# A change to a kernel

A Trainium2 kernel in Tile. Each change is traced through the code before it is run; then its result is given, and at the end why.

## The inputs

From the reference program:

~~~python
D_MODEL = 1024
BATCH = 1
SEQ = 512
DEPTH = 1
GRID_W = 64
D_MIX = 256
N_BRANCH = 4
EPS = 1e-6
HY_ORDER = 2
HY_SHORT = 3
HY_BANDS = 16
HY_EMB = 2 * HY_BANDS + 1
HY_FFN = 64
HY_TARGET = 1e-2
HY_FAST_DECAY = 0.3
HY_SLOW_DECAY = 1.5
FN_GROUPS = 4
MLA_HEADS = 4
MLA_NOPE = 64
MLA_ROPE = 32
MLA_V = 64
MLA_Q_RANK = 256
MLA_KV_RANK = 128
ROPE_THETA = 10000.0
Q_BLOCK = 128
NA_HEADS = 4
NA_HEAD_DIM = D_MIX // NA_HEADS
NA_WIN_R = 8
NA_WIN_C = 16
N_EXPERTS = 16
EC_CAPACITY_FACTOR = 2
D_FF_EXPERT = 1024
PLE_DIM = 256
HY_COLS = 3 * D_MIX
FN_COLS = D_MIX
NA_COLS = 3 * D_MIX
GATE_COLS = N_BRANCH * D_MODEL
IN_SIZES = (HY_COLS, FN_COLS, MLA_Q_RANK, MLA_KV_RANK, MLA_ROPE, NA_COLS, GATE_COLS)
IN_COLS = sum(IN_SIZES)
kernel_name = "hybrid_hyena_fnet_mla_natten_ec_moe_encoder"
~~~

The reference program's inputs, by name, type and shape:

~~~text
x: float32 [1, 512, 1024]
p: float32 [1, 1, 512, 256]
norm1_g: float32 [1, 1024]
w_in: float32 [1, 1024, 6304]
b_gate: float32 [1, 4096]
hy_conv_w: float32 [1, 3, 768]
hy_conv_b: float32 [1, 768]
hf_w1: float32 [1, 33, 64]
hf_b1: float32 [1, 64]
hf_freq: float32 [1, 2, 64]
hf_w2: float32 [1, 64, 64]
hf_b2: float32 [1, 64]
hf_w3: float32 [1, 64, 1024]
hy_skip: float32 [1, 2, 256]
q_norm_g: float32 [1, 256]
w_uq: float32 [1, 256, 384]
kv_norm_g: float32 [1, 128]
w_ukv: float32 [1, 128, 512]
rpb: float32 [1, 4, 15, 31]
w_br: float32 [1, 4, 256, 1024]
w_out: float32 [1, 1024, 1024]
norm2_g: float32 [1, 1024]
w_router: float32 [1, 1024, 16]
w_e_gate: float32 [1, 16, 1024, 1024]
w_e_up: float32 [1, 16, 1024, 1024]
w_e_down: float32 [1, 16, 1024, 1024]
norm3_g: float32 [1, 1024]
w_ple_gate: float32 [1, 1024, 1024]
w_ple_proj: float32 [1, 256, 1024]
final_g: float32 [1024]
~~~

## The kernel

This version passes the check below. Parts that the changes do not touch are left out, as marked.

~~~python
import math
from contextlib import ExitStack, contextmanager
import numpy as np
import concourse.bass as bass
from concourse import mybir
F32 = mybir.dt.float32
F32R = mybir.dt.float32r
I32 = mybir.dt.int32
U32 = mybir.dt.uint32
AF = mybir.ActivationFunctionType
ALU = mybir.AluOpType
AX = mybir.AxisListType
PSUM = bass.MemoryType.PSUM
DRAM = bass.MemoryType.DRAM
D = 1024
T = 512
R, C = 8, 64
NE, CAP = 16, 64
EPS = 1e-6
NEG = -1.0e30
TWO_PI_1 = 6.28125
TWO_PI_2 = float(np.float32(2 * math.pi - 6.28125))
TWO_PI_3 = float(np.float32(2 * math.pi - 6.28125 - float(np.float32(2 * math.pi - 6.28125))))
MAGIC = 12582912.0
PI_CLAMP = 3.1415925
TP = np.arange(T)
NAT = (TP % R) * C + TP // R
PAR = np.array([r * C + 2 * c2 + par for par in range(2) for c2 in range(32) for r in range(8)])
NW = 18
BIG = 10
HEAP = 26
MB = 11
EP = 9
NP = 14
LP = 100
FN = (2, 4)
XW = (0, 3)
SQP = (0, 2)
LB, LS, LC = 100, 0, 100
JOBS = {0: [("b", LB, 1), ("b", LB, 2)], 1: [("s", LS, 0), ("b", LB, 3)], 2: [("c", LC, 0)], 3: [("s", LS, 1)], 4: [("c", LC, 1)], 5: [("s", LS, 2)], 6: [("c", LC, 2)], 7: [("s", LS, 3)], 8: [("c", LC, 3)], 9: [("s", LS, 4)], 10: [("c", LC, 4)], 11: [("s", LS, 5)], 12: [("c", LC, 5)], 13: [("s", LS, 6)], }
KS = 4
SOLO = (14, 15)
TPOOL = 1
NB0 = 1
SM = {}
def _smalls_layout():
    off = 0
    for name, n in (("g1", 8), ("bg", 32), ("cw0", 6), ("cw1", 6), ("cw2", 6), ("cb", 6), ("sk", 4), ("qg", 2),
                    ("kg", 1), ("g3", 8), ("g2", 8), ("fr0", 1), ("fr1", 1), ("fb1", 1), ("fb2", 1)):
        SM[name] = (off, n)
        off += n
    return off
NSM = _smalls_layout()
def shape_constants():
# ... lines 55 to 78 left out
    c["c_rope"] = np.stack([np.tile(co, (4, 1)), np.tile(si, (4, 1))], axis=1)
    t01 = np.linspace(0.0, 1.0, T, dtype=f32)
    bands = np.linspace(1e-4, 15, 16, dtype=f32)
    za = ((f32(2.0 * math.pi) * np.arange(T, dtype=f32))[:, None] * bands).astype(f32) / f32(T)
    z = np.concatenate([t01[:, None], np.cos(za.astype(np.float64)), -np.sin(za.astype(np.float64))], axis=1)
    c["c_z"] = z[PAR].T
    mx, mn = math.log(1e-2) / 0.3, math.log(1e-2) / 1.5
    dl = np.abs(np.linspace(mn, mx, 256, dtype=f32))
    win = np.exp(-(t01[:, None] * dl).astype(np.float64))
    wb = win.copy()
    wb[0] = 0.0
    c["c_win"] = np.stack([win, wb], axis=1)[PAR].reshape(4, 128, 512).transpose(1, 0, 2)
    q = np.arange(128)
    cl, rq = q // 8, q % 8
    masks = []
    for typ, c0, k0, nk in ((0, 0, 0, 24), (1, 16, 8, 32), (2, 48, 40, 24)):
        cq = c0 + cl
        cs = np.clip(cq - 8, 0, 48)
        ck = k0 + np.arange(nk)
        ok = (ck[None, :] >= cs[:, None]) & (ck[None, :] < cs[:, None] + 16)
        masks.append(np.repeat(np.where(ok, 0.0, NEG), 8, axis=1))
    c["c_mask"] = np.concatenate(masks, axis=1)
    c["c_id"] = np.eye(128)
    c["c_rev"] = np.kron(np.eye(2), np.eye(64)[::-1])
    c["c_nat"] = np.tile(NAT[None, :], (128, 1))
    return {k: np.ascontiguousarray(v, dtype=np.float32) for k, v in c.items()}
def layouts(inp):
    a = {k: np.asarray(v) for k, v in inp.items()}
    x = a["x"][0]
    o = {"x": x}
    o["xT"] = x[NAT].T.reshape(8, 128, T).transpose(1, 0, 2)
    w = a["w_in"][0]
    cols = list(range(0, 768)) + list(range(768, 1024)) + list(range(1024, 1280)) + list(range(1280, 1408))
    pe = np.arange(1408, 1440)
    sw = np.concatenate([pe[16:], pe[:16]])
    cols += list(pe) + list(sw) + list(pe) + list(sw)
    cols += list(range(1440, 2208)) + list(range(2208, 6304))
    wt = w[:, cols].reshape(8, 128, 50, 128).transpose(2, 1, 0, 3).reshape(50, 128, 1024)
    o["w_in"] = wt
    o["w_br"] = a["w_br"][0].reshape(4, 2, 128, 8, 128).transpose(0, 3, 2, 1, 4).reshape(32, 128, 256)
    wuq = a["w_uq"][0].reshape(256, 4, 96)
    nope = wuq[:, :, :64].reshape(256, 256)
    pe = wuq[:, :, 64:]
    pes = np.concatenate([pe[:, :, 16:], pe[:, :, :16]], axis=2)
    wq = np.concatenate([nope, pe.reshape(256, 128), pes.reshape(256, 128)], axis=1)
    o["w_uq"] = wq.reshape(2, 128, 512).transpose(1, 0, 2)
    wkv = a["w_ukv"][0].reshape(128, 4, 128)
    o["w_ukv"] = np.concatenate([wkv[:, :, :64].reshape(128, 256), wkv[:, :, 64:].reshape(128, 256)], axis=1)
    rp = a["rpb"][0]
    pad = np.zeros((4, 15 * 31 + 128), np.float32)
    pad[:, 64:64 + 465] = rp.reshape(4, 465)
    q = np.arange(128)
    cl, rq = q // 8, q % 8
    m, rk = np.arange(32), np.arange(8)
    idx = 64 + (rk[None, None, :] - rq[:, None, None] + 7) * 31 + (m[None, :, None] + 7 - cl[:, None, None])
    o["rpb"] = pad[:, idx].transpose(1, 0, 2, 3).reshape(128, 4, 256)
    o["w_out"] = a["w_out"][0].reshape(4, 2, 128, 2, 512).transpose(3, 0, 2, 1, 4).reshape(8, 128, 1024)
    sm = np.zeros((128, NSM), np.float32)
    def put(name, v):
        off, n = SM[name]
        v = np.asarray(v).reshape(n, -1).T
        sm[:v.shape[0], off:off + n] = v
    put("g1", a["norm1_g"][0])
    put("bg", a["b_gate"][0])
    for i in range(3):
        put(f"cw{i}", a["hy_conv_w"][0, i])
    put("cb", a["hy_conv_b"][0])
    put("sk", a["hy_skip"][0])
    put("qg", a["q_norm_g"][0])
    put("kg", a["kv_norm_g"][0])
    put("g3", a["norm3_g"][0])
    put("g2", a["norm2_g"][0])
    put("fr0", a["hf_freq"][0, 0])
    put("fr1", a["hf_freq"][0, 1])
    put("fb1", a["hf_b1"][0])
    put("fb2", a["hf_b2"][0])
    o["sm"] = sm
    o["hf_w1"] = a["hf_w1"][0]
    o["hf_w2"] = a["hf_w2"][0]
    o["hf_w3"] = a["hf_w3"][0]
    o["g2b"] = a["norm2_g"]
    o["gfb"] = a["final_g"][None]
    o["p"] = a["p"][0, 0]
    o["w_router"] = a["w_router"][0].reshape(8, 128, 16).transpose(1, 0, 2)
    o["w_e_gate"] = a["w_e_gate"][0]
    o["w_e_up"] = a["w_e_up"][0]
    o["w_e_down"] = a["w_e_down"][0]
    o["w_ple_gate"] = a["w_ple_gate"][0].reshape(8, 128, 1024)
    o["w_ple_proj"] = a["w_ple_proj"][0].reshape(2, 128, 1024)
    o["pT"] = a["p"][0, 0][NAT].T.reshape(2, 128, T).transpose(1, 0, 2)
    o = {k: np.ascontiguousarray(v) for k, v in o.items()}
    o.update(shape_constants())
    return o
def body(tc, nc, A, out, dbg=None, stop=None):
    with ExitStack() as ctx:
        _body(ctx, tc, nc, A, out, dbg or {}, stop)
def _body(ctx, tc, nc, A, out, dbg, stop):
    act, dve, pool, pe, sp = nc.scalar, nc.vector, nc.gpsimd, nc.tensor, nc.sync
    def tap(name, ap, idx=None):
        if name in dbg:
            sp.dma_start(dbg[name] if idx is None else dbg[name][idx], ap)
    p0 = ctx.enter_context(tc.tile_pool(name="p0", bufs=1))
    dram = ctx.enter_context(tc.tile_pool(name="dram", bufs=1, space=DRAM))
    psum = ctx.enter_context(tc.tile_pool(name="psum", bufs=1, space=PSUM))
    NBANK = {"mm": 2, "pj": 1, "y": 1, "b": 2, "t": 2}
    def ps(tag):
        return psum.tile([128, 512], F32, name=f"ps_{tag}", tag=tag, bufs=NBANK[tag])
    sm = p0.tile([128, NSM], F32, name="sm")
    act.dma_start(sm, A["sm"])
    ident = p0.tile([128, 128], F32, name="ident")
    ones = p0.tile([128, 1], F32, name="ones")
    dve.memset(ones, 1.0)
    rfil = p0.tile([128, 4], F32, name="rfil")
    tiny = ctx.enter_context(tc.tile_pool(name="tiny", bufs=1))
    rbs = p0.tile([128, 512], F32, name="rbs")
    def S(name, i=0):
        o, n = SM[name]
        return sm[:, o + i:o + i + 1]
    hbg = p0.tile([128, 32], F32, name="hbg")
    dve.tensor_scalar(hbg, sm[:, SM["bg"][0]:SM["bg"][0] + 32], 0.5, None, op0=ALU.mult)
    def small(n, tag, dt=F32, bufs=8):
        return tiny.tile([128, 16], dt, name=tag, tag=tag, bufs=bufs)[:, :n]
    def rows(ap, b):
        return bass.AP(tensor=ap.tensor, offset=ap.offset + b * 16 * D, ap=[[D, 16], [C * D, 8], [1, D]])
    def rstd(v, scale, out=None, tag="r"):
        n = v.shape[1]
        ve = small(n, tag + "v", bufs=2)
        dve.tensor_scalar(ve, v, scale, EPS, op0=ALU.mult, op1=ALU.add)
        i = small(n, tag + "i", I32, bufs=2)
        dve.tensor_scalar(i, ve.bitcast(I32), 1, None, op0=ALU.arith_shift_right)
        dve.tensor_scalar(i, i, -1.0, 1597463007.0, op0=ALU.mult, op1=ALU.add)
        y = i.bitcast(F32)
        t = small(n, tag + "t", bufs=2)
        for it in range(3):
            dve.tensor_mul(t, y, y)
            dve.scalar_tensor_tensor(t, t, -0.5, ve, op0=ALU.mult, op1=ALU.mult)
            if it == 2:
                y2 = out if out is not None else small(n, tag + "o", bufs=2)
            else:
                y2 = y
            dve.scalar_tensor_tensor(y2, t, 1.5, y, op0=ALU.add, op1=ALU.mult)
            y = y2
        return y
    def row_bcast(r, tag="b"):
        p = ps(tag)
        for b in range(4):
            pe.matmul(p[:, b * 128:(b + 1) * 128], r[:, b:b + 1].to_broadcast([128, 128]), ident,
                      start=True, stop=True)
        return p
    ring = ctx.enter_context(tc.tile_pool(name="ring", bufs=6))
    mpool = ctx.enter_context(tc.tile_pool(name="mp", bufs=1))
    def MT(name, dt=F32):
        return mpool.tile([128, 512], dt, name=name, tag="m", bufs=MB)
    def YT(name, dt=F32R):
        return mpool.tile([128, 512], dt, name=name, tag="y", bufs=8)
    ctxL = ctx.enter_context(ExitStack())
    ctxR = ctx.enter_context(ExitStack())
    hpool = ctxL.enter_context(tc.tile_pool(name="hT", bufs=1))
    wsp = ctxL.enter_context(tc.tile_pool(name="wsplit", bufs=2))
    gp = ctxL.enter_context(tc.tile_pool(name="gp", bufs=1))
    rb = ctxL.enter_context(tc.tile_pool(name="rb", bufs=4))
    ctxB = ctxR.enter_context(ExitStack())
    pin = ctxB.enter_context(tc.tile_pool(name="pin", bufs=8, side="right"))
    heap = ctxB.enter_context(tc.tile_pool(name="heap", bufs=HEAP, side="right"))
    def H(name, dt=F32):
        return heap.tile([128, 512], dt, name=name, tag="h")
    def PIN(name):
        return pin.tile([128, 512], F32, name=name, tag="p")
    def U_():
        return gp.tile([128, 528], F32, name="U", tag="U", bufs=2)
    wq = {}
    def wload(key, src):
        t = ring.tile([128, 1024], F32, name="w", tag="w")
        sp.dma_start(t, src)
        wq[key] = t
    def wsplit(key):
        raw = wq.pop(key)
        hi = wsp.tile([128, 1024], F32R, name="whi", tag="whi")
        act.copy(hi, raw)
        lo = wsp.tile([128, 1024], F32R, name="wlo", tag="wlo")
        dve.tensor_sub(lo, raw, hi.bitcast(F32))
        return hi, lo
    def split(name, v, alloc=H, eng=dve):
        n, w = v.shape
        hi = (YT if name == "ht" else alloc)(name + "h", F32R)[0:n, 0:w]
        lo = (YT if name == "P" else MT if name == "M" else alloc)(name + "l", F32R)[0:n, 0:w]
        act.copy(hi, v)
        eng.tensor_sub(lo, v, hi.bitcast(F32))
        return hi, lo
    def mms(p, w, ws, m, ms, start, stop):
        mm3(p, w[0][:, ws], w[1][:, ws], m[0][:, ms], m[1][:, ms], start, stop)
    act.dma_start(ident, A["c_id"])
    zt = H("zt")
    act.dma_start(zt[0:33], A["c_z"])
    w1 = H("w1")
    act.dma_start(w1[0:33, 0:64], A["hf_w1"])
    act.dma_start(w1[0:64, 64:128], A["hf_w2"])
    hhi = [hpool.tile([128, 512], F32R, name=f"hhi{k}") for k in range(8)]
    hlo = [hpool.tile([128, 512], F32R, name=f"hlo{k}") for k in range(8)]
    xt_ = []
    for i in range(4):
        t = ring.tile([128, 1024], F32, name="w", tag="w")
        sp.dma_start(t.rearrange("p (k t) -> p k t", k=2), A["xT"][:, 2 * i:2 * i + 2])
        if i in XW:
            wload(XW.index(i), A["w_in"][XW.index(i)])
        xt_.append(t)
    w01 = []
    for k in range(8):
        x = xt_[k // 2][:, (k % 2) * 512:(k % 2 + 1) * 512]
        act.activation(hhi[k], x, AF.Copy, scale=S("g1", k))
        dve.scalar_tensor_tensor(hlo[k], x, S("g1", k), hhi[k].bitcast(F32), op0=ALU.mult, op1=ALU.subtract)
        if k == 1:
            w01.append(wsplit(0))
    w01.append(wsplit(1))
    sq = None
    for k in range(8):
        x = xt_[k // 2][:, (k % 2) * 512:(k % 2 + 1) * 512]
        s2 = H("sq")
        if k in SQP:
            pool.tensor_mul(s2, x, x)
        else:
            act.activation(s2, x, AF.Square)
        if sq is None:
            sq = s2
        else:
            dve.tensor_add(sq, sq, s2)
    w3 = [H("w3a"), H("w3b")]
    for o in range(2):
        sp.dma_start(w3[o][0:64], A["hf_w3"][:, o * 512:(o + 1) * 512])
    win = []
    for i in range(4):
        t = YT("win", F32)
        sp.dma_start(t, A["c_win"][:, i])
        win.append(t)
    wload(2, A["w_in"][2])
    ht = []
    for i in range(4):
        t = H("ht")
        sp.dma_start(t, A["c_ht"][i])
        ht.append(t)
    for m in range(3, 6):
        wload(m, A["w_in"][m])
    p = ps("t")
    for b in range(4):
        pe.matmul(p[:, b:b + 1], sq[:, b * 128:(b + 1) * 128], ones, start=True, stop=True)
    act.copy(rbs, row_bcast(rstd(p[:, 0:4], 1.0 / D)))
    def sin_layer(p, fr, fb):
        a = H("sa")[0:64]
        dve.tensor_scalar(a, p, S(fb)[0:64], S(fr)[0:64], op0=ALU.add, op1=ALU.mult)
        k = H("sk")[0:64]
        dve.tensor_scalar(k, a, 1.0 / (2 * math.pi), MAGIC, op0=ALU.mult, op1=ALU.add)
        dve.tensor_scalar(k, k, MAGIC, None, op0=ALU.subtract)
        for c in (TWO_PI_1, TWO_PI_2, TWO_PI_3):
            dve.scalar_tensor_tensor(a, k, -c, a, op0=ALU.mult, op1=ALU.add)
        dve.tensor_scalar(a, a, PI_CLAMP, -PI_CLAMP, op0=ALU.min, op1=ALU.max)
        act.activation(a, a, AF.Sin)
        return a
    def mm3(p, whi, wlo, mhi, mlo, start, stop):
        pe.matmul(p, whi, mhi, start=start, stop=False)
        pe.matmul(p, whi, mlo, start=False, stop=False)
        pe.matmul(p, wlo, mhi, start=False, stop=stop)
    def proj(whi, wlo):
        p = ps("mm")
        for k in range(8):
            s = slice(k * 128, (k + 1) * 128)
            mm3(p, whi[:, s], wlo[:, s], hhi[k], hlo[k], k == 0, k == 7)
        return p
    def proj_in(m, dst, view=None):
        p = proj(*(w01[m] if m < 2 else wsplit(m)))
        if view is None:
            dve.tensor_mul(dst, p, rbs)
        else:
            dve.tensor_mul(view(dst), p.rearrange("p (c a r) -> p a c r", a=2, r=8),
                           rbs.rearrange("p (c a r) -> p a c r", a=2, r=8))
    UC = []
    for m in range(6):
        U = U_()
        dve.memset(U[:, 0:1], 0.0)
        dve.memset(U[:, 527:528], 0.0)
        proj_in(m, U[:, 8:520])
        dve.tensor_copy(U[:, 1:8], U[:, 512:519])
        dve.tensor_copy(U[:, 520:527], U[:, 9:16])
        t1 = H("c1")
        act.activation(t1, U[:, 8:520], AF.Identity, bias=S("cb", m), scale=S("cw1", m))
        dve.scalar_tensor_tensor(t1, U[:, 0:512], S("cw0", m), t1, op0=ALU.mult, op1=ALU.add)
        uc = H("uc")
        ov = uc.rearrange("p (a c r) -> p a c r", a=2, r=8)
        u2 = U[:, 16:528].rearrange("p (c a r) -> p a c r", a=2, r=8)
        t2 = t1.rearrange("p (c a r) -> p a c r", a=2, r=8)
        for par in range(2):
            dve.scalar_tensor_tensor(ov[:, par], u2[:, par], S("cw2", m), t2[:, par], op0=ALU.mult, op1=ALU.add)
        tap("uc", uc, m)
        UC.append(uc)
        if m == FN[0]:
            p = ps("b")
            pe.matmul(p[0:64], w1[0:33, 0:64], zt[0:33], start=True, stop=True)
            h1 = sin_layer(p[0:64], "fr0", "fb1")
        if m == FN[1]:
            p = ps("b")
            pe.matmul(p[0:64], w1[0:64, 64:128], h1, start=True, stop=True)
            h2 = sin_layer(p[0:64], "fr1", "fb2")
    ht = [split("ht", t) for t in ht]
    Pt, Mt = [], []
    prs = ps("t")
    for i in range(4):
        fb = []
        for o in range(2):
            p = ps("b")
            pe.matmul(p, h2[:, i * 128:(i + 1) * 128], w3[o][0:64], start=True, stop=True)
            f = H("fb")
            dve.tensor_mul(f, p, win[i])
            fb.append(f)
        P_, M_, Q_ = H("P"), H("M"), H("Q")
        for o in range(2):
            s = slice(o * 256, (o + 1) * 256)
            dve.tensor_add(P_[:, s], fb[o][:, 0:256], fb[o][:, 256:512])
            dve.tensor_sub(M_[:, s], fb[o][:, 0:256], fb[o][:, 256:512])
            act.activation(fb[o], fb[o], AF.Square)
            pool.tensor_add(Q_[:, s], fb[o][:, 0:256], fb[o][:, 256:512])
        Pt.append(split("P", P_, eng=dve))
        Mt.append(split("M", M_, eng=dve))
        for j in range(4):
            pe.matmul(prs[:, i * 4 + j:i * 4 + j + 1], Q_[:, j * 128:(j + 1) * 128], ones, start=True, stop=True)
    q4 = small(16, "q4", bufs=1)
    act.copy(q4, prs[:, 0:16])
    rq = small(4, "rq", bufs=1)
    dve.tensor_reduce(rq, q4.rearrange("p (i j) -> p j i", i=4), axis=AX.X, op=ALU.add)
    rstd(rq, 1.0, out=rfil)
    tap("rfil", rfil)
    KR, KI = [], []
    for fc in range(2):
        fs = slice(fc * 128, (fc + 1) * 128)
        fi = slice(256 + fc * 128, 256 + (fc + 1) * 128)
        for src, sl, dst in ((Pt, fs, KR), (Mt, fi, KI)):
            pr = []
            for par in (1, 0):
                p = ps("b")
                for j in range(2):
                    mms(p, ht[par * 2 + j], sl, src[par * 2 + j], slice(0, 512), j == 0, j == 1)
                if par:
                    od = H("od")
                    act.copy(od, p)
            kk = [MT("K0"), MT("K1")]
            dve.tensor_add(kk[0], p, od)
            dve.tensor_sub(kk[1], p, od)
            dst.append(kk)
    if stop == "filter":
        return
    hi_t = []
    for fc in range(2):
        r = []
        for tab in range(2):
            t = H("hi")
            sp.dma_start(t, A["c_hi"][fc, :, tab])
            r.append(t)
        hi_t.append(r)
    def long_conv(z, o):
        zt = []
        for par in range(2):
            p = ps("t")
            for j in range(2):
                for c in range(2):
                    pe.transpose(p[:, j * 256 + c * 128:j * 256 + (c + 1) * 128],
                                 z[c][:, par * 256 + j * 128:par * 256 + (j + 1) * 128], ident)
            zt.append(split("zt", p))
        Aq, Wq = [], []
        for fc in range(2):
            zz = []
            for tab in range(2):
                sl = slice(tab * 256 + fc * 128, tab * 256 + (fc + 1) * 128)
                p = ps("b")
                for par in range(2):
                    for j in range(2):
                        mms(p[:, par * 256:(par + 1) * 256], ht[par * 2 + j], sl, zt[par],
                            slice(j * 256, (j + 1) * 256), j == 0, j == 1)
                od = H("od")
                act.copy(od[:, 0:256], p[:, 256:512])
                q = H("ZZ")
                dve.tensor_add(q[:, 0:256], p[:, 0:256], od[:, 0:256])
                dve.tensor_sub(q[:, 256:512], p[:, 0:256], od[:, 0:256])
                zz.append(q)
            zr, zi = zz
            s = slice(o * 256, (o + 1) * 256)
            y, m1 = H("yy"), H("m1")
            for h in range(2):
                hs = slice(h * 256, (h + 1) * 256)
                kr, ki = KR[fc][h][:, s], KI[fc][h][:, s]
                dve.tensor_mul(y[:, hs], zr[:, hs], kr)
                dve.tensor_mul(m1[:, hs], zi[:, hs], ki)
                dve.tensor_mul(zr[:, hs], zr[:, hs], ki)
                dve.tensor_mul(zi[:, hs], zi[:, hs], kr)
            dve.tensor_sub(y, y, m1)
            dve.tensor_add(zr, zr, zi)
            a_, w_ = H("AA"), H("WW")
            for t, v in ((a_, y), (w_, zr)):
                dve.tensor_add(t[:, 0:256], v[:, 0:256], v[:, 256:512])
                dve.tensor_sub(t[:, 256:512], v[:, 0:256], v[:, 256:512])
            Aq.append(a_)
            Wq.append(w_)
        res = []
        for c in range(2):
            p = ps("b")
            for par in range(2):
                n = 0
                for fc in range(2):
                    for tab, src in ((0, Aq), (1, Wq)):
                        pe.matmul(p[:, par * 256:(par + 1) * 256],
                                  src[fc][:, par * 256 + c * 128:par * 256 + (c + 1) * 128],
                                  hi_t[fc][tab][:, par * 256:(par + 1) * 256], start=n == 0, stop=n == 3)
                        n += 1
            t = H("cv")
            act.activation(t, p, AF.Identity, bias=0.0, scale=rfil[:, o * 2 + c:o * 2 + c + 1])
            dve.scalar_tensor_tensor(t, z[c], S("sk", o * 2 + c), t, op0=ALU.mult, op1=ALU.add)
            res.append(t)
        return res
    Y = {}
    @contextmanager
    def later(n):
        c = tc.cur_priority
        tc.cur_priority = c + n
        yield
        if not n:
            return
        tc.cur_priority = c
    def put_y(n, c, t):
        if "y" in dbg:
            t2 = H("ytap")
            act.copy(t2, t)
            tap("y", t2, n * 2 + c)
        hi = YT("yh")
        act.copy(hi, t)
        lo = YT("yl")
        dve.tensor_sub(lo, t, hi.bitcast(F32))
        Y[n, c] = hi, lo
    z = UC[4:6]
    cv = long_conv(z, 0)
    z = []
    for c in range(2):
        t = H("z1")
        dve.tensor_mul(t, cv[c], UC[c])
        z.append(t)
    cv = long_conv(z, 1)
    for c in range(2):
        t = H("yt")
        dve.tensor_mul(t.rearrange("p (c a r) -> p a c r", a=2, r=8),
                       cv[c].rearrange("p (a c r) -> p a c r", a=2, r=8),
                       UC[2 + c].rearrange("p (a c r) -> p a c r", a=2, r=8))
        put_y(0, c, t)
    M = [MT(f"M{d}") for d in range(8)]
    first = [True] * 8
    def gates(n):
        wbr = []
        for d in range(8):
            wload(("g", n, d), A["w_in"][18 + n * 8 + d])
            t = rb.tile([128, 256], F32, name="wb", tag="wb")
            sp.dma_start(t, A["w_br"][n * 8 + d])
            wbr.append(t)
        for d in range(8):
            bh = rb.tile([128, 256], F32R, name="bh", tag="bh", bufs=2)
            act.copy(bh, wbr[d])
            bl = rb.tile([128, 256], F32R, name="bl", tag="bl", bufs=2)
            dve.tensor_sub(bl, wbr[d], bh.bitcast(F32))
            p = proj(*wsplit(("g", n, d)))
            g = gp.tile([128, 512], F32, name="sg", tag="sg", bufs=3)
            dve.tensor_mul(g, p, rbs)
            act.activation(g, g, AF.Tanh, bias=hbg[:, n * 8 + d:n * 8 + d + 1], scale=0.5)
            q = ps("pj")
            for c in range(2):
                s = slice(c * 128, (c + 1) * 128)
                mm3(q, bh[:, s], bl[:, s], Y[n, c][0], Y[n, c][1], c == 0, c == 1)
            if first[d]:
                dve.scalar_tensor_tensor(M[d], g, 1.0, q, op0=ALU.add, op1=ALU.mult)
                first[d] = False
            else:
                dve.scalar_tensor_tensor(g, g, 1.0, q, op0=ALU.add, op1=ALU.mult)
                dve.tensor_add(M[d], M[d], g)
    if stop == "hyena":
        return
    for m in range(12, 18):
        wload(m, A["w_in"][m])
    rpb = [H("rpb0"), H("rpb1")]
    for i in range(2):
        sp.dma_start(rpb[i].rearrange("p (h m) -> p h m", h=2), A["rpb"][:, 2 * i:2 * i + 2])
    mk = [H("mk0"), H("mk1")]
    sp.dma_start(mk[0][:, 0:448], A["c_mask"][:, 0:448])
    sp.dma_start(mk[1][:, 0:192], A["c_mask"][:, 448:640])
    BM = {}
    for typ, (m0, nk, mt, mo) in enumerate(((64, 192, 0, 0), (0, 256, 0, 192), (0, 192, 1, 0))):
        for pair in range(2):
            t = H("BM")
            for hh in range(2):
                pool.tensor_add(t[:, hh * nk:(hh + 1) * nk], rpb[pair][:, hh * 256 + m0:hh * 256 + m0 + nk],
                                mk[mt][:, mo:mo + nk])
            BM[typ, pair] = t
    na = []
    for i in range(6):
        t = PIN("na")
        proj_in(12 + i, t)
        na.append(t)
    vch = []
    p = ps("t")
    vt = H("vch")
    for c in range(2):
        pe.transpose(p[:, c * 128:(c + 1) * 128], na[4 + c][:, 0:128], ident)
        pe.transpose(p[:, 256 + c * 128:256 + (c + 1) * 128], na[4 + c][:, 384:512], ident)
    act.copy(vt[0:64, 0:256], p[0:64, 0:256])
    act.copy(vt[64:128, 0:256], p[64:128, 256:512])
    vch.append(vt[:, 0:256])
    for i in range(1, 4):
        p = ps("t")
        vt = H("vch")
        for c in range(2):
            pe.transpose(p[:, c * 128:(c + 1) * 128], na[4 + c][:, 128 * i - 64:128 * i + 64], ident)
        act.copy(vt[:, 0:256], p[:, 0:256])
        vch.append(vt[:, 0:256])
    KB = ((0, 24, 0), (8, 32, 1), (24, 32, 1), (40, 24, 2))
    PIECES = (((0, 64, 0, 0), (64, 192, 1, 0)), ((0, 128, 1, 0), (128, 256, 2, 0)),
              ((0, 128, 2, 0), (128, 256, 3, 0)), ((0, 128, 3, 0), (128, 192, 0, 64)))
    for pair in range(2):
        py = ps("y")
        for b in range(4):
            k0, nkc, typ = KB[b]
            nk = nkc * 8
            if b % 2 == 0:
                pb = [ps("b"), ps("b")]
                for bb in (b, b + 1):
                    kk0, kn = KB[bb][0] * 8, KB[bb][1] * 8
                    for hh in range(2):
                        hs = slice(hh * 64, (hh + 1) * 64)
                        pe.matmul(pb[hh][:, (bb % 2) * 256:(bb % 2) * 256 + kn],
                                  na[pair][hs, bb * 128:(bb + 1) * 128],
                                  na[2 + pair][hs, kk0:kk0 + kn], start=True, stop=True)
            s = H("s")
            sv = s[:, 0:2 * nk].rearrange("p (h k) -> p h k", h=2)
# ... lines 613 to 650 left out
    for k in range(2):
        t = H("wuq")
        sp.dma_start(t, A["w_uq"][:, k])
        wuq.append(split("wuq", t))
    wukv = H("wukv")
    sp.dma_start(wukv, A["w_ukv"])
    wukv = split("wukv", wukv)
    cs_, sq_ = [], []
    for i in range(3):
# ... lines 660 to 666 left out
    for b in range(4):
        s = slice(b * 128, (b + 1) * 128)
        pe.matmul(p[:, b:b + 1], sq_[0][:, s], ones, start=True, stop=False)
        pe.matmul(p[:, b:b + 1], sq_[1][:, s], ones, start=False, stop=True)
        pe.matmul(p[:, 4 + b:5 + b], sq_[2][:, s], ones, start=True, stop=True)
    rq_ = rstd(p[:, 0:4], 1.0 / 256, tag="q")
    rk_ = rstd(p[:, 4:8], 1.0 / 128, tag="k")
    cn = []
    pq = row_bcast(rq_)
    for i in range(2):
        t = H("cn")
        dve.scalar_tensor_tensor(t, cs_[i], S("qg", i), pq, op0=ALU.mult, op1=ALU.mult)
        cn.append(split("cn", t))
    pk = row_bcast(rk_)
    t = H("cn")
    dve.scalar_tensor_tensor(t, cs_[2], S("kg"), pk, op0=ALU.mult, op1=ALU.mult)
    cn.append(split("cn", t))
    every = slice(0, 512)
    p = PIN("kpe")
# ... lines 686 to 695 left out
    for m in range(4):
        p = ps("b")
        for k in range(2):
            mms(p, wuq[k], slice(m * 128, (m + 1) * 128), cn[k], every, k == 0, k == 1)
        if m < 2:
            act.copy(qT[2 * m][0:64], p[0:64])
            act.copy(qT[2 * m + 1][0:64], p[64:128])
        else:
            t = H("qpe")
            dve.tensor_mul(t, p, rope[m - 2])
# ... lines 706 to 709 left out
    for m in range(2):
        p = ps("b")
        mms(p, wukv, slice(m * 128, (m + 1) * 128), cn[2], every, True, True)
        act.copy(kT[2 * m][0:64], p[0:64])
        act.copy(kT[2 * m + 1][0:64], p[64:128])
    V = [H("V0"), H("V1")]
    for i in range(2):
        p = ps("b")
        for j in range(2):
            b = 2 * i + j
            mms(p[:, j * 256:(j + 1) * 256], cn[2], slice(b * 128, (b + 1) * 128), wukv, slice(256, 512), True, True)
        act.copy(V[i], p)
    sc = 96.0 ** -0.5
    for pair in range(2):
        PT = {}
        for hh in range(2):
            h = 2 * pair + hh
            q_, k_ = split("qT", qT[h][0:96], eng=dve), split("kT", kT[h][0:96], eng=dve)
            Pq = []
            for b in range(4):
                p = ps("b")
                mms(p, q_, slice(b * 128, (b + 1) * 128), k_, slice(0, 512), True, True)
                mx = small(1, "mmx", bufs=4)
                dve.reduce_max(mx, p, axis=AX.X)
# ... lines 734 to 762 left out
    for i in range(4):
        t = H("ft")
        sp.dma_start(t, A["c_ft"][i])
        ft.append(split("ft", t))
    c64 = H("c64")
    sp.dma_start(c64[:, 0:256], A["c_c64"])
# ... lines 769 to 773 left out
    uk = []
    for par in range(2):
        p = ps("t")
        for j in range(2):
            for c in range(2):
                pe.transpose(p[:, j * 256 + c * 128:j * 256 + (c + 1) * 128],
                             ut[c][:, par * 256 + j * 128:par * 256 + (j + 1) * 128], ident)
        uk.append(split("uk", p))
    for c in range(2):
        e = [H("eC"), H("eS")]
        for par in range(2):
            p = ps("b")
            for j in range(2):
                mms(p, uk[par], slice(j * 256 + c * 128, j * 256 + (c + 1) * 128), ft[par * 2 + j], slice(0, 512),
                    j == 0, j == 1)
            act.copy(e[0][:, par * 256:(par + 1) * 256], p[:, 0:256])
            act.copy(e[1][:, par * 256:(par + 1) * 256], p[:, 256:512])
        p = ps("b")
        pe.matmul(p, c64[:, 0:128], e[0], start=True, stop=False)
        pe.matmul(p, c64[:, 128:256], e[1], start=False, stop=True)
        xo = H("xo")
        act.copy(xo[:, 0:256], p[:, 256:512])
# ... lines 796 to 803 left out
    xr = ctx.enter_context(tc.tile_pool(name="xr", bufs=1, side="right", reuse_waits="tile"))
    X = [xr.tile([128, D], F32, name=f"X{b}") for b in range(4)]
    nat = xr.tile([128, T], F32, name="nat")
    ia = xr.tile([128, 32], F32, name="ia")
    iap = xr.tile([128, 8], F32, name="iap")
    ii = xr.tile([128, 16], I32, name="ii")
    wr = xr.tile([128, 8, 16], F32, name="wr")
    wo = ctxR.enter_context(tc.tile_pool(name="wo", bufs=8, side="right", reuse_waits="tile"))
    def load_out(half):
        r_ = []
        for kp in range(4):
            wload("o", A["w_out"][half * 4 + kp])
            raw = wq.pop("o")
            for kk in range(2):
                r = raw[:, kk * 512:(kk + 1) * 512]
                hi = wo.tile([128, 512], F32R, name="woh", tag="woh")
                act.copy(hi, r)
                lo = wo.tile([128, 512], F32R, name="wol", tag="wol")
                dve.tensor_sub(lo, r, hi.bitcast(F32))
                r_.append((hi, lo))
        return r_
    gates(2)
# ... lines 826 to 832 left out
    xl = ctx.enter_context(tc.tile_pool(name="xl", bufs=1, reuse_waits="tile"))
    def XH(name, dt=F32):
        return xl.tile([128, 512], dt, name=name, tag="x", bufs=8)
    xT = [[XH("xT"), XH("xT")] for b in range(4)]
    xe = xl.tile([128, D], F32, name="xe")
    grow = xl.tile([128, D], F32, name="grow")
    same = xl.tile([128, 64], F32, name="same")
    one = xl.tile([128, 128], F32, name="one")
    e6 = [xl.tile([128, 64], F32, name=f"e6{i}") for i in range(2)]
    WG = [xl.tile([128, D], F32, name=f"WG{k}") for k in range(8)]
    zp = ctx.enter_context(tc.tile_pool(name="zp", bufs=5, reuse_waits="tile"))
    h2d = dram.tile([T, D], F32, name="h2d")
    ppd = dram.tile([T, D], F32, name="ppd")
    def ZT(name):
        return zp.tile([128, D], F32, name=name, tag="z")
    pT = ZT("pT")
    wpp = [ZT("wpp") for k in range(2)]
    def bcast_row(t, ap):
        act.dma_start(t, bass.AP(tensor=ap.tensor, offset=ap.offset, ap=[[0, 128], [1, D]]))
    MG = []
    for d in range(8):
        hi = YT(f"Mh{d}")
        act.activation(hi, M[d], AF.Copy, scale=0.5)
        lo = MT("Ml", F32R)
        dve.scalar_tensor_tensor(lo, M[d], 0.5, hi.bitcast(F32), op0=ALU.mult, op1=ALU.subtract)
        MG.append((hi, lo))
    wout.append(load_out(1))
    act.dma_start(wr, A["w_router"])
# ... lines 861 to 868 left out
    lgw = [xl.tile([128, 64], F32, name=f"lgw{i}") for i in range(2)]
# ... lines 870 to 875 left out
    def sumsq(t, acc, junk):
        act.activation(junk, t, AF.Square, accum_out=acc)
    def half_row(ap, b, h):
        r = rows(ap, b)
        return bass.AP(tensor=r.tensor, offset=r.offset + h * 512, ap=[*r.ap[:-1], [1, 512]])
    def project(b):
        for h in range(2):
            q = ps(("pj", "y")[h])
            for k in range(2):
                pe.matmul(q, pT[:, k * 512 + b * 128:k * 512 + (b + 1) * 128],
                          wpp[k][:, h * 512:(h + 1) * 512], start=k == 0, stop=k == 1)
            st = MT("st")
            act.activation(st, q, AF.Copy, scale=0.5)
            sp.dma_start(half_row(ppd[:], b, h), st)
# ... lines 890 to 892 left out
            p = ps("mm")
# ... lines 894 to 933 left out
    big = ctx.enter_context(tc.tile_pool(name="big", bufs=BIG, side="right", reuse_waits="tile"))
# ... lines 935 to 960 left out
    pv = p[:, 0:32].rearrange("p (a e) -> p a e", a=2)
    pe.matmul(pv, one, tv[:, :, 1, :], start=True, stop=True)
    m = xe[:, 704:720]
    dve.tensor_tensor(m, tv[:, 1, 0], pv[:, 1], op=ALU.is_ge)
# ... lines 965 to 969 left out
    dve.tensor_copy(ii, ia[:, 0:16])
    for par in range(2):
        r = slice(par * 64, (par + 1) * 64)
        dve.tensor_copy(iap[r], ia[r, 0:16].rearrange("p (a b) -> p a b", b=2)[:, :, par])
    tap("ia", ia)
    for b in range(4):
        h2 = ZT("h2")
        dve.scalar_tensor_tensor(h2, X[b], r2[:, b:b + 1], grow, op0=ALU.mult, op1=ALU.mult)
        act.dma_start(rows(h2d[:], b), h2)
    Z = [ZT(f"Z{b}") for b in range(2)]
    dst = [small(1, f"dst{i}", bufs=1) for i in range(2)]
# ... lines 981 to 985 left out
    for k in range(8):
        sp.dma_start(WG[k], A["w_ple_gate"][k])
        act.activation(WG[k], WG[k], AF.Copy, scale=S("g3", k))
    def parts(hi, lo, v, eng=dve):
        act.copy(hi, v)
        eng.tensor_sub(lo, v, hi.bitcast(F32))
    def xparts(b):
        r_ = []
        for i in range(2):
            r_.append((MT("xTh", F32R), YT("xTl")))
            parts(*r_[i], xT[b][i], pool)
        return r_
    nsplit = 0
    def gsplit(k, h, eng=dve):
        nonlocal nsplit
        hi, lo = gh_[nsplit % 2], gl_[nsplit % 2]
        nsplit += 1
        parts(hi, lo, WG[k][:, h * 512:(h + 1) * 512], eng)
        return hi, lo
    def base(i):
        bp, h = divmod(i, 2)
        p = [ps("b"), ps("b")]
        for k in range(8):
            gh, gl = gsplit(k, h, pool)
            for j in range(2):
                hi, lo = xps[2 * bp + j][k // 4]
                t = slice((k % 4) * 128, (k % 4 + 1) * 128)
                mm3(p[j], hi[:, t], lo[:, t], gh, gl, k == 0, k == 7)
        for j in range(2):
            act.copy(Z[2 * bp + j][:, h * 512:(h + 1) * 512], p[j])
# ... lines 1016 to 1027 left out
    def wtile(src):
        nonlocal n_w
        n_w += 1
        if n_w % (BIG + 6) < 6:
            t = ring.tile([128, 1024], F32, name="w", tag="w")
        else:
            t = big.tile([128, 1024], F32, name="w2", tag="w2")
        if src is not None:
            sp.dma_start(t, src)
        return t
    ys = [MT("ys"), MT("ys")]
    sg = XH("sg")
    hd = XH("hd").rearrange("p (a b c) -> p a b c", a=4, b=2)
    xts = [XH("xt").rearrange("p (a b) -> p a b", a=8) for i in range(2)]
    rowsT = []
    def fetch(e):
        r = slice((e % 2) * 64, (e % 2 + 1) * 64)
        g = pool.indirect_dma_start(out=xe[r], out_offset=None, in_=h2d[:],
                                in_offset=bass.IndirectOffsetOnAxis(ap=ii[0:64, e:e + 1], axis=0))
        p = ps("t")
        for k in range(8):
            pe.transpose(p[:, k * 64:(k + 1) * 64], xe[r, k * 128:(k + 1) * 128], ident[r, r])
        act.copy(xts[e % 2].rearrange("p a b -> p (a b)"), p)
        return g
# ... lines 1052 to 1059 left out
        g, u = ps("mm"), ps("mm")
# ... lines 1061 to 1068 left out
    def paired(y, lt, w, k0=0, k1=8):
        for k in range(k0, k1):
            for h in range(2):
                pe.matmul(y[h * 64:(h + 1) * 64], lt[:, k % 4, k // 4, :], w[k][:, h * 512:(h + 1) * 512],
                          start=k == 0, stop=k == 7)
    def down(e, wd):
# ... lines 1075 to 1083 left out
        for h in range(2):
            hs = slice(h * 64, (h + 1) * 64)
            act.activation(ys[h][r], y[hs], AF.Copy, scale=ia[hs, 16 + e:17 + e])
    def scatter(s_, hi, lo, add):
        for b in range(4):
            for h in range(2):
                p = ps("b")
                t = s_[:, b * 128:(b + 1) * 128]
                pe.matmul(p, t, hi[h], start=True, stop=False)
                pe.matmul(p, t, lo[h], start=False, stop=True)
                s = slice(h * 512, (h + 1) * 512)
                dve.tensor_add(add[b][:, s], add[b][:, s], p)
    def spread(j):
        sel = MT("sel", F32R)
        dve.tensor_scalar(sel, nat, iap[:, j:j + 1], None, op0=ALU.is_equal)
        yh, yl = [[MT("yh", F32R) for h in range(2)] for i in range(2)]
        yTh, yTl = [[YT("yT") for h in range(2)] for i in range(2)]
        for h in range(2):
            parts(yh[h], yl[h], ys[h])
# ... lines 1103 to 1108 left out
    def correct():
        sel, yTh, yTl = rowsT.pop(0)
        ch, cl = [[MT("ch", F32R) for h in range(2)] for i in range(2)]
        for h in range(2):
            c = ps("pj")
            for k in range(8):
                gh, gl = gsplit(k, h)
                t = slice((k % 4) * 128, (k % 4 + 1) * 128)
                mm3(c, yTh[k // 4][:, t], yTl[k // 4][:, t], gh, gl, k == 0, k == 7)
            parts(ch[h], cl[h], c)
        scatter(sel, ch, cl, Z)
    def embed():
# ... lines 1121 to 1131 left out
        for i, e in enumerate(SOLO):
            v = p[:, i * 64:(i + 1) * 64]
            pe.matmul(v, ia[0:64, e:e + 1].to_broadcast([64, 128]), ident[0:64, 0:64], start=True, stop=True)
            dve.tensor_scalar(e6[i], v, iap[:, 6:7], None, op0=ALU.is_equal)
        dve.tensor_scalar(same, p[:, 64:128], ia[:, 14:15], None, op0=ALU.is_equal)
# ... lines 1137 to 1152 left out
    def spread_rows(m, y, t):
        q = ps("b")
        for h in range(2):
            pe.matmul(q[h * 64:(h + 1) * 64], m[h], y[h], start=True, stop=True)
        dve.tensor_add(t, t, q)
    def row_rstd(v, tag, junk):
        a = small(1, tag + "a", bufs=2)
        sumsq(v, a, junk)
        q = ps("t")
        pe.matmul(q[:, 0:1], one, a, start=True, stop=True)
        return rstd(q[:, 0:1], 1.0 / D, tag=tag)
    def finish_start(x_, xgT, junk):
        p = ps("t")
        for k in range(4):
            pe.transpose(p[:, k * 128:(k + 1) * 128], x_[:, k * 128:(k + 1) * 128], ident)
        act.copy(xgT, p)
        r = row_rstd(x_, "u", junk)
        dve.tensor_scalar(r, r, 0.5, None, op0=ALU.mult)
        return r
    def finish_gate(c, xgT, k0, k1):
        paired(c, xgT.rearrange("p (a b c) -> p a b c", a=4, b=2), WG, k0, k1)
    def finish_end(i, x_, c, r, zg, junk):
        act.activation(zg, c, AF.Tanh, scale=r)
        dve.scalar_tensor_tensor(zg, zg, 1.0, ppg[i], op0=ALU.add, op1=ALU.mult)
        dve.tensor_add(x_, x_, zg)
        r = row_rstd(x_, "w", junk)
        dve.scalar_tensor_tensor(x_, x_, r, fin, op0=ALU.mult, op1=ALU.mult)
    fetch(0)
    for e in range(NP):
        wd = up(e)
        g = fetch(e + 1)
        if e == NP - 1:
            xg = [MT("xg") for i in range(2)]
            gather()
        down(e, wd)
# ... lines 1188 to 1190 left out
        if e == EP:
            pp = [[YT("PP", F32) for i in range(2)] for b in range(2)] + [
                [t[:, 0:512], t[:, 512:1024]] for t in (grow, pp3)]
            ppg = [rbs, MT("ppg")]
            with tc.issue_after(g.ins):
                embed()
# ... lines 1197 to 1201 left out
    correct()
    fin = YT("fin", F32)
    for h in range(2):
        hs = slice(h * 64, (h + 1) * 64)
        act.dma_start(fin[hs], bass.AP(tensor=A["gfb"].tensor, offset=A["gfb"].offset + h * 512, ap=[[0, 64], [1, 512]]))
    gfb = [YT("gfb", F32) for h in range(2)]
    for h in range(2):
        act.dma_start(gfb[h], bass.AP(tensor=A["gfb"].tensor, offset=A["gfb"].offset + h * 512, ap=[[0, 128], [1, 512]]))
# ... lines 1210 to 1218 left out
    finish_gate(c14, xgT, KS, 8)
    xgT2, zg2 = MT("xgT"), MT("zg")
    dve.scalar_tensor_tensor(xg[1], y, ia[:, 31:32], xg[1], op0=ALU.mult, op1=ALU.add)
    r15 = finish_start(xg[1], xgT2, zg2)
    c15 = ps("mm")
# ... lines 1224 to 1256 left out
_OUT = "out_0_dram"
def kernel(**inputs):
# ... lines 1259 to 1263 left out
    for name, v in layouts(inputs).items():
        key = f"in_{name}_dram"
        arrays[key] = v
        aps[name] = nc.dram_tensor(key, v.shape, mybir.dt.from_np(v.dtype), kind="ExternalInput").ap()
    out = nc.dram_tensor(_OUT, (T, D), F32, kind="ExternalOutput").ap()
# ... lines 1269 to 1273 left out
~~~

## The check

Each version is built for the chip and then run in the instruction-level simulator with its race detector on. The run must end, and the outputs must be finite and agree with the reference within bounds. A version can fail by a data race, a semaphore race, a deadlock, NaN or inf, wrong values, a read of memory that it has not written, or a refusal by the build. The simulator fills memory that was never written with NaN and refuses most reads of bytes that still belong to an earlier tile. Tile gives a tile its slot at its first write; tiles of one tag take their slots in the order in which the code first writes them, while other ready work may be reordered; a deadlock over slots is found when the kernel is built.

## Change 1, to the kernel above

~~~diff
--- before.py
+++ after.py
@@ -376,7 +376,8 @@
         if m == FN[1]:
             p = ps("b")
             pe.matmul(p[0:64], w1[0:64, 64:128], h1, start=True, stop=True)
-            h2 = sin_layer(p[0:64], "fr1", "fb2")
+            h2 = split("h2", sin_layer(p[0:64], "fr1", "fb2"))
+            w3 = [split("w3", w3[o][0:64]) for o in range(2)]
     ht = [split("ht", t) for t in ht]
     Pt, Mt = [], []
     prs = ps("t")
@@ -384,7 +385,7 @@
         fb = []
         for o in range(2):
             p = ps("b")
-            pe.matmul(p, h2[:, i * 128:(i + 1) * 128], w3[o][0:64], start=True, stop=True)
+            mms(p, h2, slice(i * 128, (i + 1) * 128), w3[o], slice(0, 512), True, True)
             f = H("fb")
             dve.tensor_mul(f, p, win[i])
             fb.append(f)
~~~

### Trace

1. The diff, hunk by hunk.
   - Hunk 1, under `if m == FN[1]` (m = 4): `h2` becomes a (hi, lo) pair from `split("h2", ...)`, and `w3` is rebound to two pairs from `split("w3", w3[o][0:64])`. All six new tiles are in heap tag "h" (HEAP = 26) with dtype F32R.
   - Hunk 2, in the filter loop: one fp32 matmul per (i, o) becomes `mms`, which is three F32R matmuls into the same `ps("b")` tile.

2. Names. `mms` is defined early and calls `mm3`, which is bound before `proj`, so before the m loop calls anything. The list comprehension reads the old `w3` completely before the assignment rebinds it. In the printed code the only later reader of `w3` is hunk 2, and `h2` is next bound by `h2 = ZT("h2")`. These close.

3. Which pool does each half use? In `split`, hi goes to YT only for "ht", while lo goes to YT for "P" and to MT for "M". "h2" and "w3" match none of these, so all six use `alloc=H`. Tags "y" and "m" keep their old first-write order.

4. Shapes and who writes the bytes. `sin_layer` returns `H("sa")[0:64]`, shape [64, 512]. Its last write is the Sin activation over all of it. `split` takes n, w = 64, 512 and writes hi[0:64, 0:512] with `act.copy` and lo with `dve.tensor_sub`. The raw w3 tiles get rows 0..63 from `sp.dma_start(w3[o][0:64], ...)`, 512 columns each. Rows 64..127 are never written; are they read? The slices handed out are [0:64], and `w[0][:, ws]` stays within them. No unwritten byte is read.

5. Operand legality. For i = 0, 1, 3 the stationary slice is columns 0:128, 128:256, 384:512 of [64, 512], giving [64, 128]. The moving operand is [64, 512]. Both start at partition 0 and both are F32R written by rounding copies or subtractions, as in the other splits. The output is [128, 512] fp32, 2048 bytes, one bank. The DVE subtraction has both SBUF inputs starting at partition 0, so the quadrant condition in the Trainium skill's VectorE page does not arise.

6. PSUM flags. `mms(..., True, True)` gives start=True on hi·hi, start=False on hi·lo, and start=False, stop=True on lo·hi. The Trainium skill's PSUM page says the first matmul clears the bank's bits and later ones accumulate. The group is alone in its bank, M = 128 covers all quadrants, and K = 64 matches on both sides. `dve.tensor_mul(f, p, win[i])` reads after the last one through Tile's dependency.

7. Do slots run out at m = 4? Live in tag "h": UC 5, raw ht 4, raw w3 2, w1 1, h1 1, sa and sk 2, giving 15. Adding six gives 21, under 26. At m = 5, c1 and the sixth uc are added after w1, h1, sa, sk and raw w3 can release. At the ht split: UC 6, raw ht 4, lo 4, h2 2, w3 4, which is 20.

8. Filter loop, tag "h". Persistent tiles are ht lo 4, UC 6, h2 and w3 6, which is 16, plus one Ph and one Mh per finished trip.
   - i = 0: 16 + fb 2 + P_, M_, Q_ 3 = 21, then Ph and Mh make 23.
   - i = 2: 20 + 2 + 3 = 25. Ph makes 26. Mh needs a free slot: fb[0] and fb[1] release after the `Q_` additions, and P_ after its split, all on earlier instructions.
   - i = 3: 22 + fb 2 = 24, P_ and M_ make 26. Can Q_ wait for ever?

9. At i = 3 the last readers of h2 and of both w3 pairs are the o = 0 and o = 1 `mms` calls, which come before both fb multiplications complete. They need only fb slots, which are available at 24. Those six slots then release without needing P_, M_ or Q_, so the count falls to 20 before Q_. The raw total of 27 is never required at once, and no cycle forms. After the loop the persistent set is 18, the same as before the change.

10. Do the other tags hold? At i = 0, Pl in tag "y" waits for win[0], whose readers are the two fb multiplications, fed only by the new pairs in "h". No new cross-tag wait cycle appears.

11. Values. Dropping lo·lo leaves an error of second order in the F32R rounding, the same scheme used by `proj` and by the following transform of P and M. The sine output is bounded by 1. `rfil` normalises the filters from the same fb values. Expert selection is sensitive to error, but this term is of the size already carried by every projection.

12. Weighing. No fault was found. The riskiest new access is the first write of Q_ at i = 3 with 26 slots taken. It is closed by `mms(p, h2, ..., w3[o], ...)` being the last use of six slots. What remains is a small numerical risk. The forecast is a pass.

Verdict before the run: it passes the check (chance of passing: 90 in 100).

### Result

The version passed the check.

## Why change 1 passed

A near version deadlocked:

~~~text
DeadlockException: Deadlock detected!
Tile bh_1642 (needed by I-1643, InstTensorCopy from kernel.py::539) is waiting for a slot of tag 'bh' (without tag= or offset=, a tile's tag is its name) of pool 'rb' (bufs=2); all of that tag's slots are held by bh_1554, bh_1598.
Tile wb_1548 (needed by I-1549, InstDMACopy from kernel.py::535) is waiting for a slot of tag 'wb' (without tag= or offset=, a tile's tag is its name) of pool 'rb' (bufs=4); all of that tag's slots are held by wb_1532, wb_1536, wb_1540, wb_1544.
Tile ps_t_718 (needed by I-719, InstMatmult from kernel.py::442) is waiting for a slot of tag 't' of pool 'psum' (bufs=2); all of that tag's slots are held by ps_t_525, ps_t_709.
[cut]
~~~

From that version to this one:

~~~diff
--- before.py
+++ after.py
@@ -262,5 +262,5 @@
         n, w = v.shape
         hi = (YT if name == "ht" else alloc)(name + "h", F32R)[0:n, 0:w]
-        lo = alloc(name + "l", F32R)[0:n, 0:w]
+        lo = (YT if name == "P" else MT if name == "M" else alloc)(name + "l", F32R)[0:n, 0:w]
         act.copy(hi, v)
         eng.tensor_sub(lo, v, hi.bitcast(F32))
@@ -379,5 +379,5 @@
             h2 = split("h2", sin_layer(p[0:64], "fr1", "fb2"))
             w3 = [split("w3", w3[o][0:64]) for o in range(2)]
-    ht = [(*split("ht", t), t) for t in ht]
+    ht = [split("ht", t) for t in ht]
     Pt, Mt = [], []
     prs = ps("t")
@@ -397,6 +397,6 @@
             act.activation(fb[o], fb[o], AF.Square)
             pool.tensor_add(Q_[:, s], fb[o][:, 0:256], fb[o][:, 256:512])
-        Pt.append(P_)
-        Mt.append(M_)
+        Pt.append(split("P", P_, eng=dve))
+        Mt.append(split("M", M_, eng=dve))
         for j in range(4):
             pe.matmul(prs[:, i * 4 + j:i * 4 + j + 1], Q_[:, j * 128:(j + 1) * 128], ones, start=True, stop=True)
@@ -416,5 +416,5 @@
                 p = ps("b")
                 for j in range(2):
-                    pe.matmul(p, ht[par * 2 + j][2][:, sl], src[par * 2 + j], start=j == 0, stop=j == 1)
+                    mms(p, ht[par * 2 + j], sl, src[par * 2 + j], slice(0, 512), j == 0, j == 1)
                 if par:
                     od = H("od")
~~~

The tight place is heap tag "h", with `HEAP = 26`. The change adds six tiles that stay live until the i = 3 `mms(p, h2, ...)` calls.

In the near version, `ht = [(*split("ht", t), t) for t in ht]` also kept the four raw tables, because `pe.matmul(p, ht[par * 2 + j][2][:, sl], ...)` read them after the loop. Its held set was ht lo 4, raw ht 4, UC 6, h2 and w3 6: 20. Trip 0 leaves P_ and M_, making 22. Trip 1 adds two fb (24), then P_ and M_ (26), and Q_ is the 27th. Q_ reads both fb tiles, so they cannot release. h2 and w3 still wait for trip 3, whose matmuls need "b" banks that only trip 2's fb writes free, and those are queued behind Q_.

The printed message shows knock-on waits; no line for tag "h" survives the cut. `ps_t_525` is likely `prs`, never drained to q4.

In the passing version `ht = [split("ht", t) for t in ht]` drops the raw tables, and the `mms` form reads only the halves. Trip 1 then needs 16 + 2 + 5 = 23. Splitting P and M costs "h" only Ph and Mh, since Pl goes to tag "y" and Ml to "m". The rule, slots taken at first write in code order within a tag, comes from the stated check. Chip behaviour: not run.

The trace in hindsight. Steps 8 and 9 decided it: the 27th tile at i = 3 is harmless because h2 and w3 have had their last readers by then, freeing six slots. The same excess at trip 1, as in the near version, would not be. The trace skipped trip 1, which recounts to 23 before Ph and Mh and 25 at most with both, with P_, M_ and Q_ still held. The pass settles the slot doubt of steps 7 to 10 and, for this test's inputs, the numerical doubt of step 11.

To carry over. When a split adds tiles that live across an unrolled loop, count the shared tag at every trip, and ask whether the last readers of those tiles can run before the tile that finds the tag full; raw copies kept beside their halves count too.
